# A change to a kernel

A Trainium2 kernel in raw Bass. Each change is traced through the code before it is run; then its result is given, and at the end why.

## The inputs

From the reference program:

~~~python
D_MODEL = 1024
BATCH = 1
SEQ = 512
DEPTH = 2
CHUNK = 64
N_EVEN = (DEPTH + 1) // 2
N_ODD = DEPTH // 2
LRU_WIDTH = 512
LRU_BLOCKS = 8
LRU_BLOCK = LRU_WIDTH // LRU_BLOCKS
LRU_CONV = 4
LRU_C = 8.0
SB_HEADS = 8
SB_HEAD_DIM = 64
SB_WIDTH = SB_HEADS * SB_HEAD_DIM
SB_QBLOCK = 128
EVEN_IN = 2 * LRU_WIDTH + 3 * SB_WIDTH
EVEN_MIX = LRU_WIDTH + SB_WIDTH
SW_HEADS = 16
SW_KV_HEADS = 4
SW_GROUPS = SW_HEADS // SW_KV_HEADS
SW_HEAD_DIM = 64
SW_WINDOW = 128
SW_WINDOW_CHUNKS = SW_WINDOW // CHUNK
ODD_IN = (SW_HEADS + 2 * SW_KV_HEADS) * SW_HEAD_DIM
ROPE_THETA = 10000.0
D_FF = 2816
FFN_CONV = 3
RMS_EPS = 1e-6
kernel_name = "hybrid_rglru_stickbreak_swa_convffn"
~~~

The reference program's inputs, by name, type and shape:

~~~text
x: float32 [1, 512, 1024]
positions: int32 [1, 512]
even_w_in: float32 [1, 1024, 2560]
even_conv_w: float32 [1, 4, 512]
even_conv_b: float32 [1, 512]
lru_w_a: float32 [1, 8, 64, 64]
lru_b_a: float32 [1, 8, 64]
lru_w_x: float32 [1, 8, 64, 64]
lru_b_x: float32 [1, 8, 64]
lru_lambda: float32 [1, 512]
even_w_out: float32 [1, 1024, 1024]
odd_w_qkv: float32 [1, 1024, 1536]
odd_sinks: float32 [1, 16]
odd_w_o: float32 [1, 1024, 1024]
ffn_w_up: float32 [2, 1024, 5632]
ffn_conv_w: float32 [2, 3, 5632]
ffn_conv_b: float32 [2, 5632]
ffn_w_down: float32 [2, 2816, 1024]
norm_mix_pre: float32 [2, 1024]
norm_mix_post: float32 [2, 1024]
norm_ffn_pre: float32 [2, 1024]
norm_ffn_post: float32 [2, 1024]
~~~

## The kernel

This version passes the check below. Parts that the changes do not touch are left out, as marked.

~~~python
from contextlib import ExitStack
import numpy as np
import concourse.bass as bass
from concourse import mybir
F32 = mybir.dt.float32
F32R = mybir.dt.float32r
BF16 = mybir.dt.bfloat16
I32 = mybir.dt.int32
ALU = mybir.AluOpType
ACT = mybir.ActivationFunctionType
AX = mybir.AxisListType
P = 128
T = 512
D = 1024
DT = D // P
TT = T // P
LRU = 512
LT = LRU // P
HD = 64
SB_HEADS = 8
F = 2816
FT = F // P
CHUNK = 64
NCH = T // CHUNK
KV = 4
EPS = 1e-6
SCALE = HD ** -0.5
MASKED = -1e30
RING = 3
UK = 8
DOWN_K = [(0, 8), (8, 16), (16, FT)]
N_IN, N_OUT, N_UP, N_DOWN, N_QKV = 10, 4, FT, 4 * len(DOWN_K), 6
U_IN = 0
U_OUT = [N_IN, 0]
U_UP = [U_OUT[0] + N_OUT, 0]
U_DOWN = [U_UP[0] + N_UP, 0]
U_QKV = U_DOWN[0] + N_DOWN
U_OUT[1] = U_QKV + N_QKV
# ... lines 39 to 44 left out
V_CONVB, V_BA, V_BX, V_LAM = V_CONV + 16, V_CONV + 20, V_CONV + 24, V_CONV + 28
V_ROWS0 = V_LAM + 4
V_ROWSF = 4 * 2 * FT
def group_of(u):
    shift = 0
    for layer in range(2):
        if u >= U_DOWN[layer] + N_DOWN:
            shift += G_SHIFT
# ... lines 53 to 65 stand in the diff
    def sem(name):
        sem_names[name] = es.enter_context(nc.semaphore(name))
        return sem_names[name]
    base = (nc.sbuf_base + 31) // 32 * 32
# ... lines 70 to 81 left out
    w_raw, w_lo, w_hi = [], [], []
# ... lines 83 to 91 left out
    ident, ones, tri, mask = (const[:, P * i:P * i + P] for i in range(4))
# ... lines 93 to 97 left out
    vec = place("vec", [P, V_ROWS0 + 2 * V_ROWSF], F32)
    nlam = place("nlam", [P, LT], F32)
    plam = place("plam", [P, LT], F32)
    narrow = place("narrow", [P, 10, 8], F32)
    std = place("std", [P, TT], F32)
    rcol = place("rcol", [P, TT], F32)
    sink = place("sink", [P, 8], F32)
    sink_row = place("sink_row", [P, 16], F32)
    rbc = place("rbc", [P, T], F32)
# ... lines 107 to 128 left out
    vrow = inbig("vrow", [P, 5, P], F32)
# ... lines 130 to 136 left out
    y_hi = inbig("y_hi", [P, DT, T], F32R)
    y_lo = inbig("y_lo", [P, DT, T], F32R)
# ... lines 139 to 151 left out
    SPAN = sum(T - P * j for j in range(TT))
    OFF = [0, T, 2 * T, T + (T - P)]
    z_s = [inbig(f"z_s{b}", [P, SPAN], F32) for b in range(3)]
    sp_lo = [at(f"sp_lo{b}", [P, SPAN], F32R, big.at_ + b * SPAN * 4) for b in range(2)]
    sp = [inbig(f"sp{b}", [P, SPAN], F32) for b in range(2)]
    sp_hi = [inbig("sp_hi0", [P, SPAN], F32R), at("sp_hi1", [P, SPAN], F32R, tmp0)]
# ... lines 158 to 160 left out
    v1 = inbig("v1", [P, TT, KV * HD], F32)
    v1s = inbig("v1s", [P, TT, KV * HD], F32)
    rp = [inbig(f"rp{b}", [P, T], F32) for b in range(2)]
    rsw = [inbig(f"rsw{b}", [P, T], F32) for b in range(2)]
    prob = [inbig(f"prob{b}", [P, 8, P], F32) for b in range(2)]
    probT = [inbig(f"probT{b}", [P, 8, P], F32) for b in range(2)]
    out_s = at("out_s", [P, TT, D], F32, big0)
    ps = es.enter_context(nc.psum_tensor("ps", [P, 8 * T], F32))
# ... lines 169 to 178 stand in the diff
    zeroed, consts_cast, vec_mm, vec_done, xt_mm, xt_copied = (sem(n) for n in (
        "zeroed", "consts_cast", "vec_mm", "vec_done", "xt_mm", "xt_copied"))
    hx_hi_done, hx_ready, post_t, x_new, m_copied = (sem(n) for n in (
        "hx_hi_done", "hx_ready", "post_t", "x_new", "m_copied"))
    sq_done, sum_done, ms_mm, std_done, rcol_done, diag_done, bc_mm, rbc_done = (sem(n) for n in (
        "sq_done", "sum_done", "ms_mm", "std_done", "rcol_done", "diag_done", "bc_mm", "rbc_done"))
    setup_v, setup_a = sem("setup_v"), sem("setup_a")
    xc_center, xc_tap, gate_mm, gate_act, lru_act, lru_dve = (sem(n) for n in (
        "xc_center", "xc_tap", "gate_mm", "gate_act", "lru_act", "lru_dve"))
    y_hi_done, y_ready = sem("y_hi_done"), sem("y_ready")
    z_mm, z_copied, abs_done, exp_done, ln_done, sp_done, sp_hi_done, sp_lo_done = (sem(n) for n in (
        "z_mm", "z_copied", "abs_done", "exp_done", "ln_done", "sp_done", "sp_hi_done", "sp_lo_done"))
    cum_mm, t_done, w_done, av_mm = (sem(n) for n in ("cum_mm", "t_done", "w_done", "av_mm"))
    scaled, center, tapped, gelu_done, prod_done, g_hi_done, g_ready = (sem(n) for n in (
        "scaled", "center", "tapped", "gelu_done", "prod_done", "g_hi_done", "g_ready"))
    rope_sw = [sem(f"rope_swapped{b}") for b in range(2)]
    rope_raw, rope_mul, rope_done, v_shift, v_raw = (sem(n) for n in (
        "rope_raw", "rope_mul", "rope_done", "v_shift", "v_raw"))
    k_copied = sem("k_copied")
    s_mm, smax_done, negm_done, p_done, ex_done, sw_step, pn_done, pt_mm, pt_copied, o_mm = (sem(n) for n in (
        "s_mm", "smax_done", "negm_done", "p_done", "ex_done", "sw_step", "pn_done", "pt_mm", "pt_copied", "o_mm"))
    out_mm, out_copied, stored = sem("out_mm"), sem("out_copied"), sem("stored")
    PHASES = [U_IN, U_OUT[0], U_UP[0], U_DOWN[0], U_QKV, U_OUT[1], U_UP[1], U_DOWN[1]]
    FFN_TAPS = V_ROWS0
    def ffn_vec(layer, what, j):
        return FFN_TAPS + V_ROWSF * layer + 2 * FT * what + j
    def gain(which, layer, i):
        c = 16 * which + 8 * layer + i
        return vec[:, c:c + 1]
    def col(c):
# ... lines 209 to 217 stand in the diff
            if i is not None:
                sp_.wait_ge(unit_done, i * per + (u - RING + 1))
            elif u >= RING:
                sp_.wait_ge(unit_done, u - RING + 1)
        def load(u, src, dst=None):
            s = u % RING
            sp_.dma_start(w_raw[s][:] if dst is None else dst, src).then_inc(w_loaded[s], 16)
        def cols(w, c0, n=2 * P):
            c = slice(c0, c0 + n) if isinstance(c0, int) else bass.ds(c0, n)
            return w[:, c].rearrange("(k p) n -> p k n", p=P)
        def whole(s, k=UK):
            return w_raw[s][:, 0:k].rearrange("p k b n -> p k (b n)")
        def load_cols(u, w, c0):
            slot_free(u)
            load(u, cols(w, c0), whole(u % RING))
        w_in, w_qkv = io["even_w_in"][0], io["odd_w_qkv"][0]
        order = [0, 256, 512, 768, 1024, 1280, 1536, 1792, 2048, 2304]
        sp_.dma_start(const[:], io["consts"]).then_inc(const_in, 16)
        xv = io["x"][0].rearrange("(t p) d -> p t d", p=P)
# ... lines 237 to 267 stand in the diff
                sp_.dma_start(gate_w[64 * a:64 * a + 64, g, :, 64 * a:64 * a + 64], wv[a]).then_inc(gates_in, 16)
        for u in range(3, N_IN):
            load_cols(u, w_in, order[u])
        for layer in range(2):
            if layer == 1:
# ... lines 273 to 283 stand in the diff
                swap(1)
                load_cols(U_QKV + 5, w_qkv, D + KV * HD)
                swap(2)
                sp_.wait_ge(rope_done, 4)
                for kv in range(KV):
                    a, b = 64 * (kv % 2), 64 * (1 - kv % 2)
                    sp_.dma_start(kr[b:b + 64, kv, :], kr[a:a + 64, kv, :]).then_inc(k_copied, 16)
# ... lines 291 to 293 left out
                sp_.wait_ge(v_raw, 4)
# ... lines 295 to 312 left out
            with sp_.Fori(0, 4) as i:
                for c, (k0, k1) in enumerate(DOWN_K):
                    u = U_DOWN[layer] + c
                    slot_free(u, i, RING)
                    src = w_down[k0 * P:k1 * P, bass.ds(i * 256, 256)].rearrange("(k p) n -> p k n", p=P)
                    load(u, src, whole(u % RING, k1 - k0))
        ov = out[0].rearrange("(t p) d -> p t d", p=P)
        for i in range(DT):
            sp_.wait_ge(out_copied, i + 1)
            sp_.dma_start(ov[:, :, P * i:P * i + P], out_s[:, :, P * i:P * i + P]).then_inc(stored, 16)
# ... lines 323 to 329 stand in the diff
                pool.wait_ge(sq_done, DT * n + i + 1)
                if i == 1:
                    if n:
                        pool.wait_ge(ms_mm, n)
                    ins = pool.tensor_tensor(sumsq[:], sq[0][:], sq[1][:], ALU.add)
# ... lines 335 to 339 left out
    def _(act):
        def split_hi(u, k=UK, i=None, per=RING, cnt=0):
            s = u % RING
            at_ = loaded_at(u)
            act.wait_ge(w_loaded[s], at_ if i is None else i * cnt + at_)
            act.activation(w_hi[s][:, 0:k], w_raw[s][:, 0:k], ACT.Copy).then_inc(w_hi_done, 1)
        def square(n, i, src):
            if i >= 2:
                act.wait_ge(sum_done, N_SUMS * n + max(1, i - 2))
            elif n:
                act.wait_ge(ms_mm, n)
            act.activation(sq[i % 2][:], src, ACT.Square).then_inc(sq_done, 1)
        def root(n):
# ... lines 353 to 366 stand in the diff
        act.activation(narrow[:, 1, 0:LT], narrow[:, 0, 0:LT], ACT.Exp, scale=-1.0).then_inc(setup_a, 1)
        def sines():
# ... lines 369 to 374 stand in the diff
                act.wait_ge(group_evac, g + 1)
                for b in range(2):
                    t = 2 * u + b
                    act.activation(xc[:, t, :], (ug, uv)[b][:], ACT.Identity, scale=col(V_CONV + 12 + t),
                                   bias=col(V_CONVB + t)).then_inc(xc_center, 1)
            if u + 2 >= 3:
                split_hi(u + 2)
# ... lines 382 to 388 left out
            if u == 5:
                act.wait_ge(setup_v, 3)
                act.wait_ge(gate_act, 2 * LT)
                for t in range(LT):
                    act.activation(lru_a[:, t, :], lru_r[:, t, :], ACT.Exp, scale=nlam[:, t:t + 1]).then_inc(lru_act, 1)
                for t in range(LT):
                    act.activation(lru_th[:, t, :], lru_r[:, t, :], ACT.Tanh, scale=plam[:, t:t + 1]).then_inc(lru_act, 1)
            if u == 6:
                act.wait_ge(lru_dve, 3)
                act.activation(lru_r[:], lru_r[:], ACT.Sqrt).then_inc(lru_act, 1)
                act.activation(gr[:], gr[:], ACT.Gelu_apprx_tanh).then_inc(lru_act, 1)
                act.preload_act_table_set("natural_log_exp_and_others")
# ... lines 401 to 427 stand in the diff
                sb_hi(h + 1)
            sb_weights(h)
            if h >= 2 and h % 2 == 0:
                sb_out(h // 2 - 1)
            if h == 1:
                split_hi(U_OUT[0] + 2)
# ... lines 434 to 444 left out
        def out_projection(layer, n):
            for j in range(N_OUT):
                u = U_OUT[layer] + j
# ... lines 448 to 450 left out
                if split:
                    split_hi(u + 2)
        def m_squares(n, u, mp, b):
# ... lines 454 to 460 stand in the diff
            g = group_of(u)
            act.wait_ge(scaled, f + 1)
# ... lines 463 to 469 stand in the diff
            v = split_at(layer, u)
            if v is not None:
                split_hi(v, i=i, cnt=32)
# ... lines 473 to 475 left out
            act.activation(tile_(g_hi, j), cv[:], ACT.Copy).then_inc(g_hi_done, 1)
        def ffn(layer):
# ... lines 478 to 484 left out
            for mp in range(4):
                for c in range(3):
# ... lines 487 to 491 left out
                    if v < U_DOWN[layer] + N_DOWN:
                        k0, k1 = DOWN_K[(3 * mp + c + 2) % 3]
                        split_hi(v, k1 - k0)
                    elif v < N_UNITS:
                        split_hi(v)
        out_projection(0, 1)
        boundary(0, 1, 2, 0, U_UP[0])
# ... lines 499 to 506 stand in the diff
                for e in range(8):
                    if e == 0:
# ... lines 509 to 515 stand in the diff
            if c == 1:
                split_hi(U_OUT[1] + 2)
            if c >= 1:
                d = c - 1
                kw = HD if d == 0 else P
                for q in range(2):
# ... lines 522 to 524 left out
                    act.activation(probT[d % 2][0:kw, 4 * q:4 * q + 4, :], bank(4 + q).rearrange("p (e k) -> p e k", k=P)[0:kw],
                                   ACT.Copy).then_inc(pt_copied, 1)
# ... lines 527 to 534 left out
    def _(dve):
        def split_lo(u, k=UK, i=None):
            s = u % RING
            dve.wait_ge(w_hi_done, u + 1 if i is None else i * RING + (u + 1))
            dve.tensor_tensor(w_lo[s][:, 0:k], w_raw[s][:, 0:k], w_hi[s][:, 0:k], ALU.subtract).then_inc(w_lo_done, 1)
# ... lines 540 to 548 left out
        def spread(n):
            dve.wait_ge(bc_mm, n + 1)
            dve.tensor_copy(rbc[:], bank(6)).then_inc(rbc_done, 1)
        dve.memset(narrow[:, 9, 0:1], EPS)
        dve.wait_ge(const_in, 16)
        dve.tensor_copy(tri_r[:], tri)
# ... lines 555 to 563 stand in the diff
            dve.tensor_copy(x[:, i, :], bank(6 + i % 2)).then_inc(xt_copied, 1)
# ... lines 565 to 572 stand in the diff
        inverse_rms(0)
        spread(0)
        chain = sem("setup_chain")
# ... lines 576 to 619 left out
        def lru_inputs():
# ... lines 621 to 625 left out
            dve.scalar_tensor_tensor(out=lru_r[:], in0=lru_r[:], scalar=1.0, in1=lru_th[:], op0=ALU.add, op1=ALU.mult).then_inc(lru_dve, 1)
        def lru_scan():
            dve.wait_ge(lru_act, 2 * LT + 1)
            dve.tensor_tensor(lru_i[:], lru_i[:], lru_r[:], ALU.mult).then_inc(lru_dve, 1)
            dve.wait_ge(lru_dve, 4)
            for t in range(LT):
                dve.tensor_tensor_scan(out=xc[:, t, :], data0=lru_a[:, t, :], data1=lru_i[:, t, :], initial=0.0,
                                       op0=ALU.mult, op1=ALU.add).then_inc(lru_dve, 1)
# ... lines 634 to 639 stand in the diff
            if u == 0:
                dve.wait_ge(rbc_done, 1)
            b0 = group_banks(g)
            if u < 2:
# ... lines 644 to 647 left out
                ins.then_inc(group_evac, 1)
# ... lines 649 to 657 left out
            elif u < 8:
                dst = {1: gr, 2: qT, 3: kT}[u // 2]
# ... lines 660 to 679 left out
                lru_inputs()
            if u == 6:
                lru_scan()
# ... lines 683 to 710 stand in the diff
            sb_t(h)
            if h + 1 < SB_HEADS:
                sb_lo(h + 1)
            if h + 2 < SB_HEADS:
                sb_z(h + 2)
            if h >= 2 and h % 2 == 0:
                sb_out(h // 2 - 1)
# ... lines 718 to 751 left out
        def ffn_up(layer, j, u, i=None):
            f = FT * layer + j
            g = group_of(u)
            b0 = group_banks(g)
# ... lines 756 to 799 left out
        def rope_finish(i, unit_):
            for b in range(2):
                dve.wait_ge(rope_sw[b], 64 * (i + 1))
                dve.tensor_tensor(rsw[b][:], rsw[b][:], sin_t[:], ALU.mult).then_inc(rope_mul, 1)
                dve.tensor_tensor(rp[b][:], rp[b][:], cos_t[:], ALU.mult).then_inc(rope_mul, 1)
            for b in range(2):
                dve.wait_ge(rope_mul, 4 * i + 2 * b + 2)
                if unit_ == "k":
                    for h in range(2):
                        hh = slice(HD * h, HD * h + HD)
                        dve.tensor_tensor(kr[hh, 2 * b + h, :], rp[b][hh, :], rsw[b][hh, :], ALU.add).then_inc(rope_done, 1)
# ... lines 811 to 849 stand in the diff
            dve.wait_ge(smax_done, c + 1)
            dve.tensor_tensor(narrow[:, o, 0:8], narrow[:, o, 0:8], sink[:], ALU.max).then_inc(sw_step, 1)
            dve.wait_ge(sw_step, 4 * c + 1)
            dve.tensor_tensor(narrow[:, o + 3, 0:8], sink[:], narrow[:, o, 0:8], ALU.subtract).then_inc(sw_step, 1)
            dve.tensor_scalar(narrow[:, o, 0:8], narrow[:, o, 0:8], -1.0, None, ALU.mult).then_inc(negm_done, 1)
        def sw_norm(c):
            kw = HD if c == 0 else P
            o = 4 * (c % 2)
            dve.wait_ge(ex_done, c + 1)
            dve.tensor_tensor(narrow[:, o + 1, 0:8], narrow[:, o + 1, 0:8], narrow[:, o + 2, 0:8], ALU.add).then_inc(sw_step, 1)
# ... lines 860 to 891 left out
        dve.tensor_copy(out_s[:, :, P * o:P * o + P], bank(o % 4).rearrange("p (t c) -> p t c", c=P)).then_inc(out_copied, 1)
    @block.tensor
    def _(pe):
        def three(dst, s_hi, s_lo, r_hi, r_lo, first, last):
            pe.matmul(dst, s_hi, r_hi, start=first, stop=False)
            pe.matmul(dst, s_hi, r_lo, start=False, stop=False)
            return pe.matmul(dst, s_lo, r_hi, start=False, stop=last)
        def unit_ready(u, i=None):
# ... lines 900 to 908 stand in the diff
        def columns(u, ks, src, b0, k_first=0, k_last=UK - 1, koff=0):
            for b in range(2):
                for k in ks:
# ... lines 912 to 922 stand in the diff
            return last
        hx = (hx_hi, hx_lo)
        y = (y_hi, y_lo)
        gg = (g_hi, g_lo)
        def mean_square(n):
# ... lines 928 to 930 left out
            pe.wait_ge(sq_done, DT * (n + 1))
            for t in range(TT):
                for src in (sumsq, *sq):
                    last = pe.matmul(bank(7)[:, t:t + 1], src[:, P * t:P * t + P], ones[:, 0:1], start=src is sumsq, stop=src is sq[1])
            last.then_inc(ms_mm, 1)
        def spread(n):
            pe.wait_ge(diag_done, n + 1)
            pe.matmul(bank(6), ones, diag[:].rearrange("p t c -> p (t c)"), start=True, stop=True).then_inc(bc_mm, 1)
# ... lines 939 to 945 stand in the diff
                    fill(k)
                for j in range(2):
                    b0 = group_banks(group_of(u + j))
                    src = y if u in U_OUT else hx
                    last = None
                    for b in range(2):
                        last = three(bank(b0 + b), *weights(u + j, k, b), src[0][:, k, :], src[1][:, k, :], k == 0, k == UK - 1)
                    if k == UK - 1:
                        last.then_inc(unit_done, 1)
        def unit(u, src, i=None):
            g = group_of(u)
            banks_free(g, i)
# ... lines 958 to 969 stand in the diff
                pe.wait_ge(xt_copied, i - 1)
# ... lines 971 to 992 stand in the diff
            if 2 <= u < 6:
                t = u - 2
                if t == 0:
# ... lines 996 to 998 left out
                for b in range(2):
                    if t:
                        pe.wait_ge(gate_act, 2 * t - 1 + b)
                    pe.matmul(bank(6 + b), gate_w[:, b, t, :], xc[:, t, :], start=True, stop=True).then_inc(gate_mm, 1)
        def sb_z(h):
            hh = slice(HD * (h % 2), HD * (h % 2) + HD)
            if h:
                pe.wait_ge(z_copied, h)
            for j in range(TT):
                dst = ps[:, OFF[j]:OFF[j] + T - P * j]
                pe.matmul(dst, kT[hh, h // 2, P * j:P * j + P], qT[hh, h // 2, P * j:T], start=True, stop=False)
                last = pe.matmul(dst[:, 0:P], ident_b[:], mask_b[:], start=False, stop=True)
            last.then_inc(z_mm, 1)
        def sb_cum(h):
# ... lines 1013 to 1015 left out
            for j in range(TT):
                for jj in range(j, TT):
                    n = T - P * jj
                    dst = ps[:, 3 * T + OFF[j] + P * (jj - j):3 * T + OFF[j] + P * (jj - j) + n]
                    for part in (sp_hi[h % 2], sp_lo[h % 2]):
                        last = pe.matmul(dst, (tri_r if jj == j else ones_r)[:], part[:, OFF[jj]:OFF[jj] + n],
                                         start=(jj == j and part is sp_hi[h % 2]), stop=(jj == TT - 1 and part is not sp_hi[h % 2]))
            last.then_inc(cum_mm, 1)
        def sb_av(h):
            ti, hh = h // 2, h % 2
            pe.wait_ge(w_done, h + 1)
            if ti >= 2 and hh == 0:
                pe.wait_ge(y_ready, 1 + ti - 1)
            for j in range(TT):
                n = T - P * j
# ... lines 1031 to 1041 stand in the diff
                sb_z(h + 2)
            sb_av(h)
        def boundary(n, bi, u):
            mean_square(n)
            spread(n)
            first_two(u, lambda k: pe.wait_ge(hx_ready, DT * (bi + 1) + k + 1),
                      fill=lambda k: mean_square(n + 1) if k == DT - 1 else None)
            spread(n + 1)
        def out_projection(layer):
            first_two(U_OUT[layer], (lambda k: pe.wait_ge(y_ready, 1 if k < LT else k - LT + 2)) if layer == 0 else
# ... lines 1052 to 1054 left out
        def ffn(layer, bi):
# ... lines 1056 to 1066 left out
            for mp in range(4):
                b0 = group_banks(g_up + mp)
# ... lines 1069 to 1077 left out
        for k in range(2, N_QKV):
            u = U_QKV + k
            if k == N_QKV - 1:
                banks_free(group_of(u))
                unit_ready(u)
                tokens(u, group_banks(group_of(u))).then_inc(unit_done, 1)
            else:
                unit(u, hx)
        def sw_scores(c):
            if c >= 2:
                pe.wait_ge(ex_done, c - 1)
            kw = HD if c == 0 else P
# ... lines 1090 to 1096 stand in the diff
            kw = HD if c == 0 else P
            pe.wait_ge(pn_done, c + 1)
            if c:
                pe.wait_ge(pt_copied, 2 * c)
            for e in range(8):
                last = pe.transpose(ps[0:kw, T * 4 + P * e:T * 4 + P * e + P], prob[c % 2][:, e, 0:kw], ident)
                if e % 4 == 3:
                    last.then_inc(pt_mm, 1)
        def sw_values(c):
            pe.wait_ge(pt_copied, 2 * (c + 1))
            if c:
                pe.wait_ge(y_ready, 1 + LT + c)
            kw = HD if c == 0 else P
            v = v1[0:HD, 0] if c == 0 else (v1[:, (c - 1) // 2] if c % 2 else v1s[:, c // 2])
            for e in range(8):
                kv, h = e % KV, e // KV
# ... lines 1113 to 1124 stand in the diff
                sw_scores(c + 2)
            sw_values(c)
        out_projection(1)
        ffn(1, 2)
        mean_square(7)
        spread(7)
        for i in range(DT):
            pe.wait_ge(x_new, 3 * DT + i + 1)
            if i >= 4:
                pe.wait_ge(out_copied, i - 3)
            for t in range(TT):
                last = pe.transpose(bank(i % 4)[:, P * t:P * t + P], x[:, i, P * t:P * t + P], ident)
# ... lines 1137 to 1152 left out
def kernel(**inputs):
# ... lines 1154 to 1156 left out
    arrays, io = {}, {}
    for name in _INS + ["consts"]:
        a = _consts() if name == "consts" else np.ascontiguousarray(inputs[name])
        arrays[f"in_{name}"] = a
        io[name] = nc.dram_tensor(f"in_{name}", a.shape, mybir.dt.from_np(a.dtype), kind="ExternalInput").ap()
# ... lines 1162 to 1165 left out
~~~

## The check

Each version is built for the chip and then run in the instruction-level simulator with its race detector on. The run must end, and the outputs must be finite and agree with the reference within bounds. A version can fail by a data race, a semaphore race, a deadlock, NaN or inf, wrong values, a read of memory that it has not written, or a refusal by the build. The simulator fills memory that was never written with NaN and refuses most reads of bytes that still belong to an earlier tile.

## Change 1, to the kernel above

~~~diff
--- before.py
+++ after.py
@@ -53,13 +53,16 @@
         elif u >= U_DOWN[layer]:
             return U_DOWN[layer] - shift + (u - U_DOWN[layer]) // len(DOWN_K)
     return u - shift
+G_QKV = group_of(U_QKV)
+def evacuated(g):
+    return g + 1 if g < G_QKV else g + 1 - N_QKV
 def dmas_of(u):
     for layer in range(2):
         if U_UP[layer] <= u < U_DOWN[layer]:
             return 2
     return 1
 def loaded_at(u):
-    return 16 * sum(dmas_of(v) for v in range(u % RING, u + 1, RING))
+    return 16 * sum(dmas_of(v) for v in range(u % RING, u + 1, RING) if v >= 2)
 def build(nc, io, out):
     es = ExitStack()
     sem_names = {}
@@ -169,10 +172,12 @@
     def bank(b, n=1):
         return ps[:, T * b:T * (b + n)]
     def group_banks(g):
-        return 2 * (g % 3)
+        return 6 if g == N_IN - 1 else 2 * (g % 3)
     const_in, vec_in, pos_in, gates_in, sink_in = (sem(n) for n in (
         "const_in", "vec_in", "pos_in", "gates_in", "sink_in"))
     x_loaded = [sem(f"x_loaded{q}") for q in range(4)]
+    first_in = [sem(f"first_in{n}") for n in range(8)]
+    first_hi, first_lo, pregain_in = sem("first_hi"), sem("first_lo"), sem("pregain_in")
     w_loaded = [sem(f"w_loaded{s}") for s in range(RING)]
     w_hi_done, w_lo_done, unit_done, group_evac = (sem(n) for n in (
         "w_hi_done", "w_lo_done", "unit_done", "group_evac"))
@@ -209,9 +214,25 @@
         return vec[:, bass.ds(c, 1)] if not isinstance(c, int) else vec[:, c:c + 1]
     def tile_(t, i):
         return t[:, bass.ds(i, 1), :].rearrange("p a t -> p (a t)") if not isinstance(i, int) else t[:, i, :]
+    def sw_banks(c):
+        return 2 * (1 - c % 2)
     def split_at(layer, u):
         return {0: u + 3, 1: u + 3, 2: None}.get(u - U_UP[layer], u + 2)
     block = es.enter_context(nc.Block())
+    def first_piece(n):
+        return n % 2, slice(2 * (n // 2), 2 * (n // 2) + 2)
+    def piece_signal(n, early, done):
+        return done if n >= 6 else early
+    def piece_wait(engine, n, early, done):
+        if n >= 6:
+            engine.wait_ge(done, n - 5)
+        else:
+            engine.wait_ge(early, n + 1)
+    def swap_halves(queue, i, b):
+        queue.wait_ge(rope_raw, 2 * i + b + 1)
+        for a in range(4):
+            c = a ^ 1
+            queue.dma_start(rsw[b][32 * a:32 * a + 32, :], rp[b][32 * c:32 * c + 32, :]).then_inc(rope_sw[b], 16)
     @block.sync
     def _(sp_):
         def slot_free(u, i=None, per=0):
@@ -237,31 +258,32 @@
         for q in range(4):
             sp_.dma_start(x_in[:, :, 256 * q:256 * q + 256], xv[:, :, 256 * q:256 * q + 256]).then_inc(x_loaded[q], 16)
             if q == 0:
-                sp_.wait_ge(zeroed, 1)
-                row = 0
-                rows = [(io[n].rearrange("l (i c) -> (l i) c", c=P), 16) for n in (
-                    "norm_mix_pre", "norm_mix_post", "norm_ffn_pre", "norm_ffn_post")]
-                rows.append((io["even_conv_w"][0].rearrange("k (i c) -> (k i) c", c=P), 16))
-                rows.append((io["even_conv_b"][0].rearrange("(i c) -> i c", c=P), 4))
-                rows.append((io["lru_b_a"][0].rearrange("(i a) c -> i (a c)", a=2), 4))
-                rows.append((io["lru_b_x"][0].rearrange("(i a) c -> i (a c)", a=2), 4))
-                rows.append((io["lru_lambda"][0].rearrange("(i c) -> i c", c=P), 4))
-                for src, n in rows:
-                    sp_.dma_start(vrow[row:row + n, 0, :], src).then_inc(vec_in, 16)
-                    row += n
-                for layer in range(2):
-                    wv = io["ffn_conv_w"][layer].rearrange("k (i c) -> (k i) c", c=P)
-                    bv = io["ffn_conv_b"][layer].rearrange("(i c) -> i c", c=P)
-                    n = 2 * FT
-                    sp_.dma_start(vrow[0:2 * n, 1 + 2 * layer, :], wv[0:2 * n]).then_inc(vec_in, 16)
-                    sp_.dma_start(vrow[0:n, 2 + 2 * layer, :], wv[2 * n:3 * n]).then_inc(vec_in, 16)
-                    sp_.dma_start(vrow[n:2 * n, 2 + 2 * layer, :], bv).then_inc(vec_in, 16)
-            if q < 2:
-                load_cols(q, w_in, order[q])
+                sp_.dma_start(vrow[0:16, 0, :], io["norm_mix_pre"].rearrange("l (i c) -> (l i) c", c=P)).then_inc(pregain_in, 16)
+            for n in (2 * q, 2 * q + 1):
+                u, ks = first_piece(n)
+                sp_.dma_start(w_raw[u][:, ks].rearrange("p k b n -> p k (b n)"),
+                              cols(w_in, order[u])[:, ks]).then_inc(first_in[n], 16)
+        row = 16
+        rows = [(io[n].rearrange("l (i c) -> (l i) c", c=P), 16) for n in ("norm_mix_post", "norm_ffn_pre", "norm_ffn_post")]
+        rows.append((io["even_conv_w"][0].rearrange("k (i c) -> (k i) c", c=P), 16))
+        rows.append((io["even_conv_b"][0].rearrange("(i c) -> i c", c=P), 4))
+        rows.append((io["lru_b_a"][0].rearrange("(i a) c -> i (a c)", a=2), 4))
+        rows.append((io["lru_b_x"][0].rearrange("(i a) c -> i (a c)", a=2), 4))
+        rows.append((io["lru_lambda"][0].rearrange("(i c) -> i c", c=P), 4))
+        for src, n in rows:
+            sp_.dma_start(vrow[row:row + n, 0, :], src).then_inc(vec_in, 16)
+            row += n
+        for layer in range(2):
+            wv = io["ffn_conv_w"][layer].rearrange("k (i c) -> (k i) c", c=P)
+            bv = io["ffn_conv_b"][layer].rearrange("(i c) -> i c", c=P)
+            n = 2 * FT
+            sp_.dma_start(vrow[0:2 * n, 1 + 2 * layer, :], wv[0:2 * n]).then_inc(vec_in, 16)
+            sp_.dma_start(vrow[0:n, 2 + 2 * layer, :], wv[2 * n:3 * n]).then_inc(vec_in, 16)
+            sp_.dma_start(vrow[n:2 * n, 2 + 2 * layer, :], bv).then_inc(vec_in, 16)
         load_cols(2, w_in, order[2])
         sp_.dma_start(pos_i[:], io["positions"][0:1, :].broadcast_to([P, T])).then_inc(pos_in, 16)
         sp_.dma_start(sink_row[:], io["odd_sinks"][0:1, :].broadcast_to([P, 16])).then_inc(sink_in, 16)
-        sp_.wait_ge(zeroed, 2)
+        sp_.wait_ge(zeroed, 1)
         for g, name in enumerate(("lru_w_a", "lru_w_x")):
             wv = io[name][0].rearrange("(i a) c d -> a c i d", a=2)
             for a in range(2):
@@ -273,11 +295,7 @@
                 for j, c0 in enumerate((D, 0, 256)):
                     load_cols(U_QKV + j, w_qkv, c0)
                 def swap(i):
-                    for b in range(2):
-                        sp_.wait_ge(rope_raw, 2 * i + b + 1)
-                        for a in range(4):
-                            c = a ^ 1
-                            sp_.dma_start(rsw[b][32 * a:32 * a + 32, :], rp[b][32 * c:32 * c + 32, :]).then_inc(rope_sw[b], 16)
+                    swap_halves(sp_, i, 0)
                 load_cols(U_QKV + 3, w_qkv, 512)
                 swap(0)
                 load_cols(U_QKV + 4, w_qkv, 768)
@@ -323,7 +341,6 @@
         sp_.wait_ge(stored, 16 * DT)
     @block.gpsimd
     def _(pool):
-        pool.memset(vrow[:], 0.0).then_inc(zeroed, 1)
         pool.memset(gate_w[:], 0.0).then_inc(zeroed, 1)
         for n in range(8):
             for i in range(1, N_SUMS + 1):
@@ -353,14 +370,19 @@
             act.wait_ge(ms_mm, n + 1)
             act.activation(std[:], bank(7)[:, 0:TT], ACT.Sqrt, scale=1.0 / D, bias=eps).then_inc(std_done, 1)
         eps = narrow[:, 9, 0:1]
-        split_hi(0)
-        act.wait_ge(vec_done, 1)
+        def first_split_hi(n):
+            u, ks = first_piece(n)
+            act.wait_ge(first_in[n], 16)
+            act.activation(w_hi[u][:, ks], w_raw[u][:, ks], ACT.Copy).then_inc(piece_signal(n, first_hi, w_hi_done), 1)
         for i in range(DT):
+            if i == 0:
+                act.wait_ge(vec_done, 1)
             act.wait_ge(xt_copied, i + 1)
             act.activation(hx_hi[:, i, :], x[:, i, :], ACT.Identity, scale=gain(0, 0, i)).then_inc(hx_hi_done, 1)
+            if i % 2 == 0:
+                first_split_hi(i)
+                first_split_hi(i + 1)
             square(0, i, x[:, i, :])
-            if i == 1:
-                split_hi(1)
         split_hi(2)
         root(0)
         act.wait_ge(setup_v, 1)
@@ -369,6 +391,26 @@
             act.wait_ge(setup_v, 2)
             act.activation(sin_t[:], ang[:], ACT.Sin).then_inc(setup_a, 1)
             act.activation(cos_t[:], angc[:], ACT.Sin).then_inc(setup_a, 1)
+        def sb_softplus(h):
+            b = h % 2
+            act.wait_ge(z_copied, h + 1)
+            if h >= 2:
+                act.wait_ge(cum_mm, h - 1)
+            act.activation(sp[b][:], z_s[h % 3][:], ACT.Abs).then_inc(abs_done, 1)
+            act.wait_ge(abs_done, h + 1)
+            act.activation(sp[b][:], sp[b][:], ACT.Exp, scale=-1.0).then_inc(exp_done, 1)
+            act.wait_ge(exp_done, h + 1)
+            act.activation(sp[b][:], sp[b][:], ACT.Ln, bias=1.0).then_inc(ln_done, 1)
+        def sb_weights(h):
+            act.wait_ge(t_done, h + 1)
+            act.activation(z_s[h % 3][:], z_s[h % 3][:], ACT.Exp).then_inc(w_done, 1)
+        def sb_out(ti):
+            act.wait_ge(av_mm, 2 * ti + 2)
+            act.activation(y_hi[:, LT + ti, :], bank(6 + ti % 2), ACT.Copy).then_inc(y_hi_done, 1)
+        def sb_hi(h):
+            act.wait_ge(sp_done, h + 1)
+            act.activation(sp_hi[h % 2][:], sp[h % 2][:], ACT.Copy).then_inc(sp_hi_done, 1)
+        act.wait_ge(vec_done, 2)
         for u in range(N_IN):
             g = group_of(u)
             if u < 2:
@@ -401,27 +443,9 @@
             if u == 7:
                 act.wait_ge(lru_dve, 4 + LT + 1)
                 act.activation(y_hi[:, 0:LT, :], lru_r[:], ACT.Copy).then_inc(y_hi_done, 1)
-        def sb_softplus(h):
-            b = h % 2
-            act.wait_ge(z_copied, h + 1)
-            if h >= 2:
-                act.wait_ge(cum_mm, h - 1)
-            act.activation(sp[b][:], z_s[h % 3][:], ACT.Abs).then_inc(abs_done, 1)
-            act.wait_ge(abs_done, h + 1)
-            act.activation(sp[b][:], sp[b][:], ACT.Exp, scale=-1.0).then_inc(exp_done, 1)
-            act.wait_ge(exp_done, h + 1)
-            act.activation(sp[b][:], sp[b][:], ACT.Ln, bias=1.0).then_inc(ln_done, 1)
-        def sb_weights(h):
-            act.wait_ge(t_done, h + 1)
-            act.activation(z_s[h % 3][:], z_s[h % 3][:], ACT.Exp).then_inc(w_done, 1)
-        def sb_out(ti):
-            act.wait_ge(av_mm, 2 * ti + 2)
-            act.activation(y_hi[:, LT + ti, :], bank(6 + ti % 2), ACT.Copy).then_inc(y_hi_done, 1)
-        def sb_hi(h):
-            act.wait_ge(sp_done, h + 1)
-            act.activation(sp_hi[h % 2][:], sp[h % 2][:], ACT.Copy).then_inc(sp_hi_done, 1)
-        sb_softplus(0)
-        sb_hi(0)
+            if u == 8:
+                sb_softplus(0)
+                sb_hi(0)
         sb_softplus(1)
         for h in range(SB_HEADS):
             if h + 1 < SB_HEADS:
@@ -454,7 +478,7 @@
             if b == 0:
                 act.wait_ge(m_copied, 4 * (n // 2) + mp + 1)
             else:
-                act.wait_ge(group_evac, group_of(u) + 1)
+                act.wait_ge(group_evac, evacuated(group_of(u)))
             square(n, 2 * mp + b, m[:, 2 * mp + b, :])
         def ffn_up(layer, j, u, i=None):
             f = FT * layer + j
@@ -463,7 +487,7 @@
             if i is not None or j or layer:
                 act.wait_ge(prod_done, f)
             act.activation(cg[:], ug[:], ACT.Identity, scale=col(ffn_vec(layer, 2, j)), bias=col(ffn_vec(layer, 3, j))).then_inc(center, 1)
-            act.wait_ge(group_evac, g + 1 if i is None else i * RING + (g + 1))
+            act.wait_ge(group_evac, evacuated(g) if i is None else i * RING + evacuated(g))
             if i is not None or j or layer:
                 act.wait_ge(g_ready, f)
             act.activation(cv[:], uv[:], ACT.Identity, scale=col(ffn_vec(layer, 2, j + FT)), bias=col(ffn_vec(layer, 3, j + FT))).then_inc(center, 1)
@@ -499,8 +523,18 @@
         ffn(0)
         boundary(1, 3, 0, 1, U_QKV)
         for k in range(N_QKV):
-            if k != 2:
-                split_hi(U_QKV + k + (3 if k < 2 else 2))
+            if 2 < k < N_QKV - 1:
+                split_hi(U_QKV + k + 2)
+            if k < N_QKV - 1:
+                swap_halves(act, k, 1)
+            else:
+                act.wait_ge(unit_done, U_QKV + k + 1)
+                for t in range(TT):
+                    c = T * group_banks(group_of(U_QKV + k)) + 256 * t
+                    act.activation(v1[:, t, :], ps[:, c:c + 256], ACT.Identity, scale=rcol[:, t:t + 1]).then_inc(v_raw, 1)
+            if k < 2:
+                split_hi(U_QKV + k + 3)
+        split_hi(U_OUT[1] + 1)
         for c in range(NCH + 1):
             if c < NCH:
                 kw = HD if c == 0 else P
@@ -509,7 +543,7 @@
                         act.wait_ge(negm_done, c + 1)
                         if c >= 2:
                             act.wait_ge(pt_mm, 2 * (c - 1))
-                    bk = bank(2 * (c % 2), 2).rearrange("p (e k) -> p e k", k=P)
+                    bk = bank(sw_banks(c), 2).rearrange("p (e k) -> p e k", k=P)
                     act.activation(prob[c % 2][:, e, 0:kw], bk[:, e, 0:kw], ACT.Exp, bias=narrow[:, 4 * (c % 2), e:e + 1],
                                    accum_out=narrow[:, 4 * (c % 2) + 1, e:e + 1]).then_inc(p_done, 1)
                 act.activation(narrow[:, 4 * (c % 2) + 2, 0:8], narrow[:, 4 * (c % 2) + 3, 0:8], ACT.Exp).then_inc(ex_done, 1)
@@ -555,9 +589,12 @@
         dve.tensor_copy(ones_r[:], ones)
         dve.tensor_copy(ident_b[:], ident)
         dve.tensor_copy(mask_b[:], mask).then_inc(consts_cast, 1)
-        split_lo(0)
+        def first_split_lo(n):
+            u, ks = first_piece(n)
+            piece_wait(dve, n, first_hi, w_hi_done)
+            dve.tensor_tensor(w_lo[u][:, ks], w_raw[u][:, ks], w_hi[u][:, ks], ALU.subtract).then_inc(piece_signal(n, first_lo, w_lo_done), 1)
         dve.wait_ge(vec_mm, 1)
-        dve.tensor_copy(vec[:], bank(5)[:, 0:V_ROWS0 + 2 * V_ROWSF]).then_inc(vec_done, 1)
+        dve.tensor_copy(vec[:, 0:16], bank(5)[:, 0:16]).then_inc(vec_done, 1)
         dve.wait_ge(vec_done, 1)
         for i in range(DT):
             dve.wait_ge(xt_mm, i + 1)
@@ -565,8 +602,12 @@
             dve.wait_ge(hx_hi_done, i + 1)
             dve.scalar_tensor_tensor(out=hx_lo[:, i, :], in0=x[:, i, :], scalar=gain(0, 0, i), in1=hx_hi[:, i, :],
                                      op0=ALU.mult, op1=ALU.subtract).then_inc(hx_ready, 1)
-            if i == 1:
-                split_lo(1)
+            if i % 2 == 0:
+                first_split_lo(i)
+                first_split_lo(i + 1)
+        dve.wait_ge(vec_mm, 2)
+        dve.tensor_copy(vec[:, 16:V_ROWS0 + 2 * V_ROWSF], bank(5)[:, 16:V_ROWS0 + 2 * V_ROWSF]).then_inc(vec_done, 1)
+        dve.wait_ge(vec_done, 2)
         lam = vec[:, V_LAM:V_LAM + LT]
         dve.scalar_tensor_tensor(out=narrow[:, 0, 0:LT], in0=lam, scalar=-1.0, in1=lam, op0=ALU.mult, op1=ALU.max).then_inc(setup_v, 1)
         split_lo(2)
@@ -634,6 +675,23 @@
             dve.wait_ge(lru_act, 2 * LT + 2)
             dve.wait_ge(lru_dve, 4 + LT)
             dve.tensor_tensor(lru_r[:], xc[:], gr[:], ALU.mult).then_inc(lru_dve, 1)
+        def sb_z(h):
+            dve.wait_ge(z_mm, h + 1)
+            if h >= 3:
+                dve.wait_ge(av_mm, h - 2)
+            dve.tensor_copy(z_s[h % 3][:], bank(0, 3)[:, 0:SPAN]).then_inc(z_copied, 1)
+        def sb_t(h):
+            dve.wait_ge(cum_mm, h + 1)
+            dve.tensor_tensor(z_s[h % 3][:], z_s[h % 3][:], bank(3, 3)[:, 0:SPAN], ALU.subtract).then_inc(t_done, 1)
+        def sb_out(ti):
+            dve.wait_ge(y_hi_done, 1 + ti + 1)
+            dve.tensor_tensor(y_lo[:, LT + ti, :], bank(6 + ti % 2), y_hi[:, LT + ti, :], ALU.subtract).then_inc(y_ready, 1)
+        def sb_softplus(h):
+            dve.wait_ge(ln_done, h + 1)
+            dve.scalar_tensor_tensor(out=sp[h % 2][:], in0=z_s[h % 3][:], scalar=0.0, in1=sp[h % 2][:], op0=ALU.max, op1=ALU.add).then_inc(sp_done, 1)
+        def sb_lo(h):
+            dve.wait_ge(sp_hi_done, h + 1)
+            dve.tensor_tensor(sp_lo[h % 2][:], sp[h % 2][:], sp_hi[h % 2][:], ALU.subtract).then_inc(sp_lo_done, 1)
         for u in range(N_IN):
             g = group_of(u)
             dve.wait_ge(unit_done, u + 1)
@@ -683,28 +741,12 @@
             if u == 7:
                 dve.wait_ge(y_hi_done, 1)
                 dve.tensor_tensor(y_lo[:, 0:LT, :], lru_r[:], y_hi[:, 0:LT, :], ALU.subtract).then_inc(y_ready, 1)
-        def sb_z(h):
-            dve.wait_ge(z_mm, h + 1)
-            if h >= 3:
-                dve.wait_ge(av_mm, h - 2)
-            dve.tensor_copy(z_s[h % 3][:], bank(0, 3)[:, 0:SPAN]).then_inc(z_copied, 1)
-        def sb_t(h):
-            dve.wait_ge(cum_mm, h + 1)
-            dve.tensor_tensor(z_s[h % 3][:], z_s[h % 3][:], bank(3, 3)[:, 0:SPAN], ALU.subtract).then_inc(t_done, 1)
-        def sb_out(ti):
-            dve.wait_ge(y_hi_done, 1 + ti + 1)
-            dve.tensor_tensor(y_lo[:, LT + ti, :], bank(6 + ti % 2), y_hi[:, LT + ti, :], ALU.subtract).then_inc(y_ready, 1)
-        dve.wait_ge(y_ready, 1)
-        def sb_softplus(h):
-            dve.wait_ge(ln_done, h + 1)
-            dve.scalar_tensor_tensor(out=sp[h % 2][:], in0=z_s[h % 3][:], scalar=0.0, in1=sp[h % 2][:], op0=ALU.max, op1=ALU.add).then_inc(sp_done, 1)
-        def sb_lo(h):
-            dve.wait_ge(sp_hi_done, h + 1)
-            dve.tensor_tensor(sp_lo[h % 2][:], sp[h % 2][:], sp_hi[h % 2][:], ALU.subtract).then_inc(sp_lo_done, 1)
-        sb_z(0)
-        sb_z(1)
-        sb_softplus(0)
-        sb_lo(0)
+            if u == 8:
+                dve.wait_ge(y_ready, 1)
+                sb_z(0)
+                sb_softplus(0)
+                sb_lo(0)
+                sb_z(1)
         for h in range(SB_HEADS):
             if h + 1 < SB_HEADS:
                 sb_softplus(h + 1)
@@ -811,39 +853,29 @@
                 else:
                     chunks = [t[b][:].rearrange("p (c t) -> p c t", t=CHUNK) for t in (rp, rsw)]
                     dve.tensor_tensor(qr[:, unit_, :, b, :], chunks[0], chunks[1], ALU.add).then_inc(rope_done, 1)
-        pairs = {0: (0, "k"), 1: (1, 0), 2: (2, 1), 3: (3, 2), 4: (4, 3)}
-        last = None
-        for k in range(N_QKV):
+        for k in range(N_QKV - 1):
             u = U_QKV + k
             b0 = group_banks(group_of(u))
-            if last is not None:
-                rope_finish(*last)
-                last = None
+            if k > 2:
+                split_lo(u + 2)
+            if k:
+                rope_finish(k - 1, "k" if k == 1 else k - 2)
+                dve.wait_ge(rope_done, 2 * k + 2)
             dve.wait_ge(unit_done, u + 1)
-            if k == N_QKV - 1:
-                for t in range(TT):
-                    c = T * b0 + 256 * t
-                    dve.tensor_scalar(v1[:, t, :], ps[:, c:c + 256], rcol[:, t:t + 1], None, ALU.mult).then_inc(v_raw if t < TT - 1 else group_evac, 1)
-                dve.wait_ge(group_evac, group_of(u) + 1)
-                dve.tensor_copy(narrow[:, 8, 0:1], rcol[:, 0:1]).then_inc(v_raw, 1)
-            else:
-                i, dst = pairs[k]
-                dve.wait_ge(rope_done, 2 * i + 2) if i else None
-                for b in range(2):
-                    if k == 0:
-                        dve.tensor_tensor(rp[b][:], bank(b0 + b), rbc[:], ALU.mult).then_inc(rope_raw, 1)
-                    else:
-                        dve.scalar_tensor_tensor(out=rp[b][:], in0=bank(b0 + b), scalar=SCALE, in1=rbc[:], op0=ALU.mult, op1=ALU.mult).then_inc(rope_raw, 1)
-                dve.wait_ge(rope_raw, 2 * i + 2)
-                dve.tensor_copy(narrow[:, 8, 0:1], rcol[:, 0:1]).then_inc(group_evac, 1)
-                last = pairs[k]
-            if k != 2:
-                split_lo(u + (3 if k < 2 else 2))
+            for b in range(2):
+                if k == 0:
+                    dve.tensor_tensor(rp[b][:], bank(b0 + b), rbc[:], ALU.mult).then_inc(rope_raw, 1)
+                else:
+                    dve.scalar_tensor_tensor(out=rp[b][:], in0=bank(b0 + b), scalar=SCALE, in1=rbc[:], op0=ALU.mult, op1=ALU.mult).then_inc(rope_raw, 1)
+            if k < 2:
+                split_lo(u + 3)
+        rope_finish(N_QKV - 2, N_QKV - 3)
+        split_lo(U_OUT[1] + 1)
         def sw_max(c):
             kw = HD if c == 0 else P
             o = 4 * (c % 2)
             dve.wait_ge(s_mm, c + 1)
-            bk = bank(2 * (c % 2), 2).rearrange("p (e k) -> p e k", k=P)
+            bk = bank(sw_banks(c), 2).rearrange("p (e k) -> p e k", k=P)
             if c >= 2:
                 dve.wait_ge(ex_done, c - 1)
             dve.tensor_reduce(narrow[:, o, 0:8], bk[:, :, 0:kw], AX.X, ALU.max).then_inc(smax_done, 1)
@@ -900,9 +932,15 @@
             pe.wait_ge(w_lo_done, u + 1 if i is None else i * RING + (u + 1))
         def banks_free(g, i=None):
             if i is not None:
-                pe.wait_ge(group_evac, i * RING + (g - 2))
+                pe.wait_ge(group_evac, i * RING + evacuated(g - 3))
             elif g >= 3:
-                pe.wait_ge(group_evac, g - 2)
+                q = g - 3 - G_QKV
+                if 0 <= q < N_QKV - 1:
+                    pe.wait_ge(rope_raw, 2 * q + 2)
+                elif q == N_QKV - 1:
+                    pe.wait_ge(v_raw, TT)
+                else:
+                    pe.wait_ge(group_evac, evacuated(g - 3))
         def weights(u, k, b):
             s = u % RING
             return w_hi[s][:, k, b, :], w_lo[s][:, k, b, :]
@@ -912,11 +950,13 @@
                     last = three(bank(b0 + b), *weights(u, k, b), src[0][:, k + koff, :], src[1][:, k + koff, :],
                                  k + koff == k_first, k + koff == k_last)
             return last
-        def tokens(u, b0):
+        def tokens(u, b0, fill=None):
             s = u % RING
             for t in range(TT):
                 dst = ps[:, T * b0 + 256 * t:T * b0 + 256 * t + 256]
                 tt = slice(P * t, P * t + P)
+                if fill is not None:
+                    fill(t)
                 for k in range(UK):
                     r = [w[s][:, k].rearrange("p b n -> p (b n)") for w in (w_hi, w_lo)]
                     last = three(dst, hx_hi[:, k, tt], hx_lo[:, k, tt], r[0], r[1], k == 0, k == UK - 1)
@@ -939,7 +979,8 @@
         def first_two(u, ready, fill=None):
             for j in range(2):
                 banks_free(group_of(u + j))
-                unit_ready(u + j)
+                if u:
+                    unit_ready(u + j)
             for k in range(UK):
                 ready(k)
                 if fill is not None:
@@ -958,12 +999,8 @@
             unit_ready(u, i)
             columns(u, range(UK), src, group_banks(g)).then_inc(unit_done, 1)
         pe.wait_ge(const_in, 16)
-        pe.wait_ge(vec_in, 16 * 15)
-        c = 0
-        for r, n in enumerate([V_ROWS0] + [4 * FT] * 4):
-            last = pe.transpose(bank(5)[:, c:c + n], vrow[0:n, r, :], ident[0:n, 0:n])
-            c += n
-        last.then_inc(vec_mm, 1)
+        pe.wait_ge(pregain_in, 16)
+        pe.transpose(bank(5)[:, 0:16], vrow[0:16, 0, :], ident[0:16, 0:16]).then_inc(vec_mm, 1)
         def turn(i):
             pe.wait_ge(x_loaded[i // 2], 16)
             if i >= 2:
@@ -971,22 +1008,37 @@
             for t in range(TT):
                 last = pe.transpose(bank(6 + i % 2)[:, P * t:P * t + P], x_in[:, t, P * i:P * i + P], ident)
             last.then_inc(xt_mm, 1)
+        def turn_vectors():
+            pe.wait_ge(vec_in, 16 * 14)
+            pe.wait_ge(vec_done, 1)
+            c = 0
+            for r, n in enumerate([V_ROWS0] + [4 * FT] * 4):
+                last = pe.transpose(bank(5)[:, c:c + n], vrow[0:n, r, :], ident[0:n, 0:n])
+                c += n
+            last.then_inc(vec_mm, 1)
         turn(0)
         turn(1)
         def fill_start(k):
             if k + 2 < DT:
                 turn(k + 2)
+            if k == DT - 2:
+                turn_vectors()
             if k == DT - 1:
                 pe.wait_ge(xt_copied, DT)
                 mean_square(0)
-        first_two(U_IN, lambda k: pe.wait_ge(hx_ready, k + 1), fill=fill_start)
+        def start_ready(k):
+            pe.wait_ge(hx_ready, k + 1)
+            if k % 2 == 0:
+                piece_wait(pe, k, first_lo, w_lo_done)
+                piece_wait(pe, k + 1, first_lo, w_lo_done)
+        first_two(U_IN, start_ready, fill=fill_start)
         spread(0)
-        pe.wait_ge(vec_done, 1)
+        pe.wait_ge(vec_done, 2)
         pe.wait_ge(gates_in, 64)
         for u in range(2, N_IN):
             if u < 8:
                 unit(u, hx)
-            else:
+            elif u == 8:
                 banks_free(group_of(u))
                 unit_ready(u)
                 tokens(u, group_banks(group_of(u))).then_inc(unit_done, 1)
@@ -1031,11 +1083,14 @@
                 last = pe.matmul(bank(6 + ti % 2)[HD * hh:HD * hh + HD, P * j:T], v0[:, j, HD * h:HD * h + HD],
                                  z_s[h % 3][:, OFF[j]:OFF[j] + n], start=(j == 0), stop=(j == TT - 1))
             last.then_inc(av_mm, 1)
-        pe.wait_ge(group_evac, N_IN)
+        pe.wait_ge(group_evac, N_IN - 2)
         pe.wait_ge(consts_cast, 1)
         sb_z(0)
-        sb_z(1)
         pe.wait_ge(gate_act, 2 * LT)
+        u = N_IN - 1
+        unit_ready(u)
+        tokens(u, group_banks(group_of(u)), fill=lambda t: sb_z(1) if t == 2 else None).then_inc(unit_done, 1)
+        pe.wait_ge(group_evac, N_IN)
         for h in range(SB_HEADS):
             sb_cum(h)
             if h + 2 < SB_HEADS:
@@ -1090,7 +1145,7 @@
             k0 = 0 if c == 0 else CHUNK * (c - 1)
             for e in range(8):
                 kv, hh = e % KV, slice(HD * (e // KV), HD * (e // KV) + HD)
-                dst = ps[:, T * 2 * (c % 2) + P * e:T * 2 * (c % 2) + P * e + kw]
+                dst = ps[:, T * sw_banks(c) + P * e:T * sw_banks(c) + P * e + kw]
                 last = pe.matmul(dst, qr[hh, kv, c].rearrange("p g t -> p (g t)"), kr[hh, kv, k0:k0 + kw], start=True, stop=True)
             last.then_inc(s_mm, 1)
         def sw_turn(c):
@@ -1113,12 +1168,12 @@
                 dst = bank(6)[HD * h:HD * h + HD, P * kv:P * kv + P]
                 last = pe.matmul(dst, v[:, HD * kv:HD * kv + HD], probT[c % 2][0:kw, e, :], start=True, stop=True)
             last.then_inc(o_mm, 1)
-        pe.wait_ge(group_evac, group_of(U_QKV + N_QKV))
+        pe.wait_ge(k_copied, 64)
         pe.wait_ge(rope_done, 12)
-        pe.wait_ge(k_copied, 64)
+        sw_scores(0)
+        pe.wait_ge(v_raw, TT)
+        sw_scores(1)
         pe.wait_ge(v_shift, 32)
-        sw_scores(0)
-        sw_scores(1)
         for c in range(NCH):
             sw_turn(c)
             if c + 2 < NCH:
~~~

### Trace

1. The hunks, in diff order.
 - Helpers: `evacuated(g)` leaves the six QKV groups out of the `group_evac` count. `loaded_at` skips units 0 and 1.
 - Declarations: `group_banks(9)` becomes 6. New semaphores are `first_in[0..7]`, `first_hi`, `first_lo` and `pregain_in`. `sw_banks(c)` swaps the score banks. Piece helpers and `swap_halves` are added.
 - SP: units 0 and 1 arrive in eight pieces, `vrow` rows 0..15 come first, and `zeroed` is awaited at 1. `swap` carries only b=0.
 - Pool: the `vrow` memset goes.
 - ACT: piecewise splits, softplus(0) at u=8, swaps for b=1, and the `v1` evacuation.
 - DVE: `vec` is copied in two parts, z(0), softplus(0), lo(0) and z(1) move to u=8, and the QKV loop is reordered.
 - PE: `turn_vectors`, new waits in `banks_free`, unit 9 mixed with `sb_z(1)`, and a new start for the window scores.

2. Does dropping the `vrow` memset expose unwritten bytes? Slice 0 is read over `V_ROWS0` rows. The DMAs write 16 + 48 + 16 + 4·4 = 96 rows, which matches if `V_CONV` is 64 (its definition is left out, but four 16-row gains precede it). Slices 1 and 3 get `0:2*n` = 0:88, and slices 2 and 4 get 0:44 and 44:88. The reads take 4·FT = 88. The remaining DMAs number 8 + 6 = 14, as in `16 * 14`, and row block 0..15 is covered by `pregain_in`. Every byte read has a writer. The single remaining memset makes `zeroed` 1, matching SP.

3. Bank 5 and `vec`. The first transpose sets `vec_mm` 1, DVE copies columns 0:16, and `vec_done` becomes 1. `gain(0,0,i)` needs only columns 0..7. `turn_vectors` waits for `vec_done` 1 before rewriting bank 5, and DVE waits for `vec_mm` 2 before columns 16..447. Unit 2 uses banks 4,5, and PE waits for `vec_done` 2 first. ACT waits for 2 before the unit loop. Its earlier `narrow` work waits for `setup_v` 1, which DVE issues after `vec_done` 2.

4. Start-up cycle? PE issues turns 0 and 1, then k=0 needs `hx_ready` 1 and `first_lo` 1, 2. ACT produces hx_hi(0), then pieces 0,1; DVE produces hx_lo(0), then their low parts. Neither needs PE beyond turn(0). At k=2 pieces 2,3 cover ks 2:4. At k=6 pieces 6,7 signal `w_hi_done` and `w_lo_done` 1 and 2, with waits n-5 = 1, 2. Turn(7) is issued at k=5, so DVE completes i=7 before its wait on `vec_mm` 2, which PE issues at k=6. `split_hi(2)` makes `w_hi_done` 3, the value `split_lo(2)` expects.

5. Load counts: slot 0 receives its first `w_loaded` increment from unit 3; `loaded_at(3)` = 16. Unit 2 gives 16. Unit 3's load waits for `unit_done` 1, which follows all pieces of unit 0. The counts agree.

6. Unit 9 in banks 6,7. The gate matmuls used these banks, and PE waits for `gate_act` 8. `sb_z(0)` spans 1280 columns, banks 0..2; groups 6 (0,1) and 7 (2,3) are evacuated at `group_evac` 8. Group 8 sits in 4,5, untouched. `sb_z(1)` falls at t=2, between closed token groups and in other banks, after `z_copied` 1, so no accumulation bit in banks 6,7 is disturbed. The Trainium skill's PSUM page limits clearing to the written bank and quadrants. `sb_cum(0)` (banks 3..5) and `sb_av` (6,7) come after `group_evac` 10.

7. Could u=8 deadlock? DVE evacuates group 8 and takes `z_mm` 1, which PE issued without needing anything further. ACT at u=8 finishes `split_hi(10)` before softplus(0), then hi(0) waits for `sp_done` 1 from DVE. DVE lo(0) gets `sp_hi_done` 1, then z(1) waits for `z_mm` 2. PE's unit 9 needs `w_lo_done` 10, which the two-unit lead supplies from u=7. The chain drains.

8. Earlier writes to `z_s` and `sp` inside `big`: the LRU buffers die at `y_ready` 1, which DVE awaits before z(0). `hx_hi` and `hx_lo` are still read by unit 9; their placement is left out, so an overlap cannot be shown. `sp_hi1` at `tmp0` is written only after `sp_done` 2, past unit 9's `unit_done`.

9. QKV evacuation. The release of group G+q is `rope_raw` 2q+2 for q 0..4 and `v_raw` 4 for q=5; `banks_free(G+3)` waits for 2, and `banks_free(G+5)` for 6. Group G+9 waits for `evacuated(G+6)` = G+1, exactly the earlier G increments plus one. The loop form `i*RING + evacuated(g-3)` equals the old value for layer 0 and six less for layer 1. ACT's `m_squares` and `ffn_up` use the same shift. The other printed `group_evac` waits, ACT's `g + 1` for u < 2 and PE's `N_IN - 2` and `N_IN`, name groups before QKV; further ones, if any, lie in omitted lines.

10. Rope order. After `rope_finish(0)` `rope_done` is 4, and k=1 waits 2·1+2 = 4; k=2 waits 6; after the last it is 12, as PE expects. `rp[b]` is rewritten only after that wait, and `rope_sw[b]` reached 64(i+1) before its use, with b=0 from SP and b=1 from ACT. The low splits are +3, +4, +5, +6, +7, each once and in order. ACT's high splits have the same order.

11. At k=4 `split_lo(QKV+6)` now precedes `rope_raw` 9. Does SP load that unit before `swap(4)`? Lines 291-293 are hidden. The old code needed swap(3), swap(4) and this load before `v_raw` 4, so those stand in the three lines; the visible pattern puts each load ahead of its swap. With the load before `swap(4)`, it needs only `unit_done` QKV+4, which PE reaches with `rope_raw` 2. A contrary order would hang but is not shown.

12. `v1` on ACT: the PSUM read, SBUF output and `[P,1]` scale are legal. `rcol` is ordered through `diag_done`, PE's spread and `unit_done`. Four increments give `v_raw` 4, the SP and PE values.

13. Score banks. With 10+4+22+4 groups before it, G_QKV is 40 (taking `G_SHIFT` as 8), so the v group 45 lies in banks 0,1. `sw_scores(0)` writes 2,3, last read as group 43, covered by `rope_done` 12. `sw_scores(1)` writes 0,1 after `v_raw` 4. Banks 4,5 (group 44) are free before `sw_turn`. Writers, max and exp all use `sw_banks(c)`. The output projection follows the last `y_ready`, hence the last exp.

14. Weighing: no printed line gives a fault. The riskiest new access is `sw_scores(1)` into the v group's banks, closed by `pe.wait_ge(v_raw, TT)`. Residual risk is the hidden SP order, hidden `group_evac` waits and the placement of `hx`. The forecast is a pass.

Verdict before the run: it passes the check (chance of passing: 80 in 100).

### Result

The version passed the check.

## Why change 1 passed

A near version deadlocked:

~~~text
DeadlockException: Deadlock detected!
simulate(): machine quiescent with 47 timeline(s) still parked — deadlock:
  core 0 I-1219: parked on SemWait { wait: SyncWait { sync_type: semaphore, id: 177, ant_name: Some("rope_raw"), wait_mode: sem_ge_imm, wait_value: Some(8), wait_reg: None }, receive_overhead_ns: 4 }
  core 0 I-2640: parked on SemWait { wait: SyncWait { sync_type: semaphore, id: 123, ant_name: Some("w_hi_done"), wait_mode: sem_ge_imm, wait_value: Some(54), wait_reg: None }, receive_overhead_ns: 7 }
[cut]
~~~

From that version to this one:

~~~diff
--- before.py
+++ after.py
@@ -524,4 +524,6 @@
         boundary(1, 3, 0, 1, U_QKV)
         for k in range(N_QKV):
+            if 2 < k < N_QKV - 1:
+                split_hi(U_QKV + k + 2)
             if k < N_QKV - 1:
                 swap_halves(act, k, 1)
@@ -531,6 +533,7 @@
                     c = T * group_banks(group_of(U_QKV + k)) + 256 * t
                     act.activation(v1[:, t, :], ps[:, c:c + 256], ACT.Identity, scale=rcol[:, t:t + 1]).then_inc(v_raw, 1)
-            if k != 2:
-                split_hi(U_QKV + k + (3 if k < 2 else 2))
+            if k < 2:
+                split_hi(U_QKV + k + 3)
+        split_hi(U_OUT[1] + 1)
         for c in range(NCH + 1):
             if c < NCH:
~~~

The place most likely to break is DVE's new order in the QKV loop. For `k > 2` it runs `split_lo(u + 2)` before the multiplies that raise `rope_raw`. U_QKV is 10+4+22+12 = 48, so at k=3 it waits for `w_hi_done` 49+5 = 54, ACT's split of unit 53. ACT must reach that split without needing `rope_raw` 8. Here `if 2 < k < N_QKV - 1: split_hi(U_QKV + k + 2)` stands before `swap_halves(act, k, 1)`, so it does.

The near version ran the swap first at k=3. `swap_halves` then waits for 2·3+1+1 = 8, which only DVE's k=3 multiplies supply, and they stand behind the wait for 54. The message shows exactly these values: `rope_raw` 8 and `w_hi_done` 54. It names no engine, so I-1219 as ACT and I-2640 as DVE is likely, and the rest is cut. At k=4 the same pair would be 10 and 55 (not run).

For k=0 and k=1 DVE multiplies first and splits afterwards, so ACT's swap-then-split order is safe there. Before the change SP did both swaps and DVE split after raising `rope_raw`, so no such cycle existed.

The rule comes from the code and message: two in-order streams must not each place their wait ahead of the increment the other awaits.

On a chip. No chip run of this version is shown, and a pass in the simulator leaves that open.

The trace in hindsight. The forecast was right, but the trace never tested the place where the near version broke. Step 10 came closest: it listed the splits +3 to +7 and found "ACT's high splits have the same order", without placing each split against ACT's own swap wait. Step 11 saw `split_lo` move ahead of `rope_raw`, but followed only SP's load and not ACT's `split_hi`. Step 14 put the risk in the score banks. Step 11 guessed the hidden SP lines; steps 2, 7, 8, 9 and 13 leaned on left-out definitions or lines. The pass settles, for the simulator, the doubts about SP order, hidden `group_evac` waits and the placement of `hx_hi` and `hx_lo`.

To carry over. When DMA issue moves onto a compute engine's queue and another engine's loop is reordered, write each engine's waits and increments for one trip side by side, and check that the two do not each wait before the increment that the other needs.
